# A change to a kernel

A Trainium2 kernel in Tile. Each change is traced through the code before it is run; then its result is given, and at the end why.

## The inputs

From the reference program:

~~~python
D_MODEL = 2048
BATCH = 1
SEQ = 256
DEPTH = 1
W_RWKV = D_MODEL // 4
HEAD_DIM_RWKV = 64
N_HEADS_RWKV = W_RWKV // HEAD_DIM_RWKV
LORA_DECAY = 64
LORA_ICLR = 64
LORA_VRES = 32
LORA_GATE = 128
RWKV_GN_EPS = 64e-5
W_GDN = D_MODEL // 4
HEAD_DIM_GDN = 128
N_HEADS_GDN = W_GDN // HEAD_DIM_GDN
CONV_WIDTH = 4
GDN_CHUNK = 64
W_DIFF = D_MODEL // 2
HEAD_DIM_DIFF = 64
N_HEADS_DIFF = W_DIFF // (2 * HEAD_DIM_DIFF)
Q_BLOCK = 128
RWKV_COLS = 3 * W_RWKV + LORA_DECAY + LORA_ICLR + LORA_GATE
GDN_COLS = 4 * W_GDN + 2 * N_HEADS_GDN
DIFF_COLS = 3 * W_DIFF
N_IN = RWKV_COLS + GDN_COLS + DIFF_COLS
MIX_WIDTH = W_RWKV + W_GDN + W_DIFF
FFN_HIDDEN = -(-8 * D_MODEL // (3 * 256)) * 256
NORM_EPS = 1e-6
kernel_name = "hybrid_rwkv7_gdn_diffattn_block"
_first_inputs = setup_inputs
_narrow_inputs = setup_inputs
~~~

## The kernel

This version passes the check below. Parts that the changes do not touch are left out, as marked.

~~~python
from contextlib import ExitStack
import numpy as np
import concourse.bass as bass
import concourse.tile as tile
from concourse import mybir
F32 = mybir.dt.float32
F32R = mybir.dt.float32r
AF = mybir.ActivationFunctionType
ALU = mybir.AluOpType
AX = mybir.AxisListType
PSUM = bass.MemoryType.PSUM
P = 128
T = 256
D = 2048
KT = D // P
H_RW, N_RW = 8, 64
H_G = 4
H_D = 8
FFN = 5632
NH = FFN // P
COL_RW = 0
COL_G = 1792
COL_D = 3848
EPS = 1e-6
GN_EPS = 64e-5
CDEC = float(np.exp(-0.5))
OSPLIT = 8
TOKB = 4
NORM_AT = 8
AY = 2
WARM = 5
AHEAD = 2
FIRST = 8
PARTS = (12, 8, 8, 8, 8)
SEVEN = (1, 3, 5)
START = ((0, 1), (1, 1)) + tuple((k, 2) for k in range(2, 16, 2))
SET_NLE = "natural_log_exp_and_others"
SET_SIG = "sigmoid_and_others"
SET_SILU = "silu_and_others"
VCOLS = {}
def _vec_layout():
    off = 0
    for name, n in (
        ("attn_w", 16), ("ffn_w", 16), ("mu", 14), ("w0", 4), ("a0", 4), ("k_k", 4), ("k_a", 4),
        ("r_k", 4), ("ln_w", 4), ("ln_b", 4), ("conv", 48), ("qn", 1), ("kn", 1), ("gn", 1),
        ("sub", 1), ("lq1", 1), ("lk1", 1), ("lq2", 1), ("lk2", 1), ("alog", 4), ("dtb", 4),
    ):
        VCOLS[name] = (off, n)
        off += n
    return off
NV = _vec_layout()
CCOLS = {}
def _constants():
    parts = []
    off = 0
    def add(name, a):
        nonlocal off
        CCOLS[name] = (off, a.shape[1])
        off += a.shape[1]
        parts.append(a.astype(np.float32))
# ... lines 61 to 73 left out
    add("eps", np.tile(np.array([[EPS, GN_EPS, np.log(P ** -0.5)]]), (P, 1)))
    return np.ascontiguousarray(np.concatenate(parts, 1))
CONST = _constants()
EYE32 = np.ascontiguousarray(np.tile(np.eye(32, dtype=np.float32).reshape(1, 32, 32), (64, 1, 1)))
class Queue:
    def __init__(self, tc, eng):
        self.tc, self.eng, self.on, self.last = tc, eng, False, None
    def __getattr__(self, name):
        call = getattr(self.eng, name)
        def queued(*a, **kw):
            r = call(*a, **kw)
            ins = getattr(r, "ins", r)
            if self.on:
                if self.last is not None:
                    self.tc.add_manual_dep(
                        ins, self.last.name,
                        mybir.DependencyInfo(mybir.DependencyClass.NoSync, mybir.DependencyReason.DATA),
                        reason="order of the source")
                self.last = ins
            return r
        return queued
class Acts:
    def __init__(self, tc, eng):
        self.tc, self.nc, self.eng = tc, tc.nc, eng
        self.cur, self.pre, self.members = None, None, []
    def _dep(self, frm, to):
        self.tc.add_manual_dep(
            frm, to.name,
            mybir.DependencyInfo(mybir.DependencyClass.NoSync, mybir.DependencyReason.DATA),
            reason="table window")
    def window(self, name):
        if name == self.cur:
            return
        ins = self.nc.scalar.preload_act_table_set(name)
        ins = getattr(ins, "ins", ins)
        for m in self.members:
            self._dep(ins, m)
        if self.pre is not None:
            self._dep(ins, self.pre)
        self.cur, self.pre, self.members = name, ins, []
    def __call__(self, out, in_, func, **kw):
        r = self.eng.activation(out, in_, func, **kw)
        i = getattr(r, "ins", r)
        self._dep(i, self.pre)
        self.members.append(i)
        return r
def trunk(tc, A, out, dbg=None):
    nc = tc.nc
    V, S, G, TE = Queue(tc, nc.vector), Queue(tc, nc.scalar), nc.gpsimd, Queue(tc, nc.tensor)
    act = Acts(tc, S)
    def show(name, ap):
        if dbg is not None:
            dbg(tc, name, ap)
    def pool(name, bufs=1, side="left", space=None):
        kw = {} if space is None else {"space": space}
        if space is None:
            kw["side"] = side
        cm = tc.tile_pool(name=name, bufs=bufs, **kw)
        return cm, cm.__enter__()
    def close(cm):
        cm.__exit__(None, None, None)
    cm_const, pc = pool("const")
# ... lines 136 to 139 left out
    def nm(s):
        uid[0] += 1
        return f"{s}_{uid[0]}"
    def mmbank():
        return mm_pool.tile([P, 512], F32, tag="mm", name=nm("mm"))
    def rwbank():
        return rw_ps.tile([P, 512], F32, tag="rw", name=nm("rw"))
    tog = [0, 0]
    def gdbank(i=None):
        if i is None:
            tog[1] ^= 1
            i = tog[1]
        return gd_ps.tile([P, 512], F32, tag=f"gd{i}", name=nm("gd"))
    def anybank():
        tog[0] ^= 1
        return rwbank() if tog[0] else gdbank()
    cst = pc.tile([P, CONST.shape[1]], F32, name="cst")
    vec = pc.tile([P, NV], F32, name="vec")
    def C(name):
        o, n = CCOLS[name]
        return cst[:, o:o + n]
    def vcol(name, j=0, n=1):
        o, _ = VCOLS[name]
        return vec[:, o + j:o + j + n]
    ident = C("ident")
    eps_c = C("eps")[:, 0:1]
    gneps_c = C("eps")[:, 1:2]
    lnsc_c = C("eps")[:, 2:3]
    drv = pc.tile([P, 64], F32, name="drv")
# ... lines 169 to 172 left out
    ones1 = pc.tile([P, P], F32R, name="ones1")
    rst = pc.tile([P, 12], F32, name="rst")
    rs1, lnr1, rsq64, ss2, rs2 = rst[:, 0:2], rst[:, 2:4], rst[:, 4:6], rst[:, 6:8], rst[:, 8:10]
    ssq = pc.tile([P, 8], F32, name="ssq")
    cm_raw, p_raw = pool("raw", 4)
    cm_hi, p_hi = pool("hi", 4)
    cm_lo, p_lo = pool("lo", 4)
    LA = 3
    units = []
    def unit(w, cols, k0, nk):
        wv = w.rearrange("(k p) c -> p k c", p=P)
        units.append(([wv[:, k0:k0 + nk, c:c + n] for c, n in cols], nk, [n for _, n in cols]))
        return len(units) - 1
    raws, staged = {}, {}
    state = {"fetched": 0, "next": 0}
    def fetch_upto(i):
        while state["fetched"] <= min(i, len(units) - 1):
# ... lines 190 to 192 left out
            if u < 2 * len(START):
                raw = p_x.tile([P, 1024], F32, tag="raw", name=nm("raw"), bufs=FIRST + 1)
            else:
                raw = p_raw.tile([P, 1024], F32, tag="raw", name=nm("raw"))
# ... lines 197 to 202 left out
    def stage_upto(i):
        fetch_upto(min(i + FIRST - LA, 2 * len(START) - 1))
        fetch_upto(i)
        while state["next"] <= min(i, len(units) - 1):
            u = state["next"]
            srcs, nk, ns = units[u]
            n = sum(ns)
            hi = p_hi.tile([P, 1024], F32R, tag="hi", name=nm("hi"))
            lo = p_lo.tile([P, 1024], F32R, tag="lo", name=nm("lo"))
            r, h, l = raws.pop(u), hi[:, :nk * n], lo[:, :nk * n]
            S.copy(h, r)
            V.tensor_tensor(l, r, h.bitcast(F32), op=ALU.subtract)
            staged[u] = (h.rearrange("p (k c) -> p k c", c=n), l.rearrange("p (k c) -> p k c", c=n))
            state["next"] += 1
    def take(u):
        stage_upto(u + LA)
        return staged.pop(u)
    w_in, w_out, w_fi, w_fo = A["w_in"], A["w_out"], A["w_ffn_in"], A["w_ffn_out"]
    def chunk(w, col, k0=0, k1=KT, koff=0):
        return [(unit(w, [(col, 512)], koff + k, 2), k, 2) for k in range(k0, k1, 2)]
    plan = {"rk": [], "lora": []}
# ... lines 224 to 226 left out
    for name, col in (("rr", 0), ("rv", 1024)):
        plan[name] = chunk(w_in, col)
    for i, name in ((3, "gz"), (0, "gq"), (1, "gk"), (2, "gv")):
        plan[name] = chunk(w_in, COL_G + 512 * i)
# ... lines 231 to 238 left out
    jobs = []
    def spawn(gen, steps=0):
        jobs.append(gen)
        for _ in range(steps):
            advance(gen)
        return gen
    def advance(gen):
        if gen not in jobs:
            return False
        try:
            next(gen)
            return True
        except StopIteration:
            jobs.remove(gen)
            return False
    def finish(gen):
        while gen in jobs:
            tick()
    def tick():
        for g in list(jobs):
            advance(g)
    def after(first, then):
        first, then = getattr(first, "ins", first), getattr(then, "ins", then)
        act._dep(then, first)
    def products(banks, ul, i, xs, n=512, parts=False):
        u, k0, nk = ul[i]
        wh, wl = take(u)
        if parts:
            seq = [(t, k, p_) for k in range(nk) for p_ in range(3) for t in range(2)]
        else:
            seq = [(t, k, p_) for t in range(2) for k in range(nk) for p_ in (0, 2, 1)]
        seen = [0, 0]
        for t, k, p_ in seq:
            seen[t] += 1
            xh, xl = xs(k0 + k)
            state["mm"] = TE.matmul(banks[t][:, 0:n], lhsT=(xl if p_ == 1 else xh)[:, t * P:(t + 1) * P],
                                    rhs=(wl if p_ == 2 else wh)[:, k, :], start=(i == 0 and seen[t] == 1),
                                    stop=(i == len(ul) - 1 and seen[t] == 3 * nk))
    def proj(ul, xs):
        banks = [mmbank(), mmbank()]
        for i in range(len(ul)):
            products(banks, ul, i, xs)
            tick()
        return banks
    def rsq(out_, in_, scale=1.0, bias=None, b2=None):
        act(out_, in_, AF.Ln, scale=scale, bias=eps_c[:in_.shape[0]] if bias is None else bias)
        if b2 is None:
            act(out_, out_, AF.Exp, scale=-0.5)
        else:
            act(out_, out_, AF.Exp, scale=-0.5, bias=b2)
    cm_hT, p_hT = pool("hT")
    hTh = p_hT.tile([P, KT, T], F32R, name="hTh")
    hTl = p_hT.tile([P, KT, T], F32R, name="hTl")
    cm_l, p_l = pool("lora")
    lora = p_l.tile([P, 512], F32, name="lora")
    glora = p_l.tile([P, 512], F32, name="glora")
    xs1 = p_l.tile([P, T], F32, name="xs1")
    def hx(k):
        return hTh[:, k, :], hTl[:, k, :]
# ... lines 298 to 302 left out
    for _ in range(WARM):
# ... lines 304 to 306 left out
    def load_x():
        xTs = {}
        def fetch_x(q):
            if q < len(START):
                k0, n = START[q]
                xTs[q] = p_x.tile([P, 2, T], F32, tag="xT", name=nm("xT"), bufs=FIRST // 2 + 1)
                (nc.sync if q else nc.scalar).dma_start(xTs[q][:, 0:n, :], xT_in[:, k0:k0 + n, :])
                fetch_upto(2 * q + 1)
        for q in range(FIRST // 2):
            fetch_x(q)
        for q, (k0, n) in enumerate(START):
            fetch_x(q + FIRST // 2)
            xT = xTs.pop(q)
            xsq = p_x.tile([P, 2, T], F32, tag="xsq", name=nm("xsq"), bufs=2)
            for j in range(n):
                k = k0 + j
                S.activation(hTh[:, k, :], xT[:, j, :], AF.Copy, scale=vcol("attn_w", k))
                V.scalar_tensor_tensor(hTl[:, k, :], xT[:, j, :], vcol("attn_w", k), hTh[:, k, :].bitcast(F32),
                                       op0=ALU.mult, op1=ALU.subtract)
            act(xsq[:, 0:n, :], xT[:, 0:n, :], AF.Square)
            for j in range(n):
# ... lines 328 to 332 left out
        nc.sync.dma_start(cst, A["const"])
        yield
        nc.sync.dma_start(lora[0:64, :], A["w_lora_b"])
        nc.sync.dma_start(lora[64:128, :], A["a_lora_b"])
        nc.sync.dma_start(glora, A["g_lora_b"])
    def first_norm():
        b = rwbank()
# ... lines 340 to 343 left out
        act(rs1, lnr1, AF.Exp, scale=-0.5)
        V.tensor_tensor(rsq64, rs1, rs1, op=ALU.mult)
# ... lines 346 to 376 left out
    sgx = prq.tile([P, T], F32, name="sgx")
    bon = prq.tile([P, 4, T], F32, name="bon")
    Yt = prq.tile([P, 2, 512], F32, name="Yt")
    gns = prq.tile([P, 2, 32], F32, name="gns")
    cm_rw, pr = pool("rwp")
    KKR = pr.tile([P, 4, 4, 2, 64], F32, name="KKR")
    AH = pr.tile([P, 4, 2, 4, 128], F32, name="AH")
    KBt = pr.tile([P, 3, 4, 128], F32, name="KBt")
    VU = pr.tile([P, 4, 8, 64], F32, name="VU")
    XT = pr.tile([P, 32, 64], F32, name="XT")
    Pm = pr.tile([P, 32, 32], F32, name="Pm")
# ... lines 388 to 391 left out
    Sbd = pr.tile([P, 4, 128], F32, name="Sbd")
    PC = pr.tile([P, 4, 4], F32, name="PC")
    stmp = pr.tile([P, 4, 64], F32, name="stmp")
    cm_re, pe = pool("rwe", side="right")
    rT = pe.tile([P, 4, T], F32, name="rT")
    kT = pe.tile([P, 4, T], F32, name="kT")
    vT = pe.tile([P, 4, T], F32, name="vT")
    cs = pe.tile([P, 4, T], F32, name="cs")
    Pr = pe.tile([P, 4, 4, 65], F32, name="Pr")
    Pi = pe.tile([P, 4, T], F32, name="Pi")
    aT = pe.tile([P, 4, T], F32, name="aT")
    kk = pe.tile([P, 4, T], F32, name="kk")
    tmp4 = pe.tile([P, 4, T], F32, name="tmp4")
    KB = pe.tile([P, 4, 4, 2, 64], F32, name="KB")
# ... lines 406 to 414 left out
    def tokens(banks, n=512):
        res = []
        for t in range(2):
            tk = p_tok.tile([P, 512], F32, tag="tok", name=nm("tok"), bufs=TOKB)
            S.activation(tk[:, 0:n], banks[t][:, 0:n], AF.Copy, scale=rs1[:, t:t + 1])
            res.append(tk)
        return res
    def turned(toks, i, bank):
        for j in range(2):
            for t in range(2):
                TE.transpose(bank[:, j * T + t * P:j * T + (t + 1) * P],
                             toks[t][:, (2 * i + j) * P:(2 * i + j + 1) * P], ident)
        return bank
    def shift_evac(bank, j, ct, dst):
        src = bank[:, j * T:(j + 1) * T]
        S.activation(dst, src, AF.Copy, scale=omu[:, ct:ct + 1])
        V.scalar_tensor_tensor(dst[:, 1:T], src[:, 0:T - 1], vcol("mu", ct), dst[:, 1:T],
                               op0=ALU.mult, op1=ALU.add)
    def v16(t):
        return t.rearrange("p a (c t) -> p (a c) t", t=64)
# ... lines 435 to 456 left out
    def fill_rw(scr):
        for bl in range(2):
            nc.scalar.dma_start(scr[32 * bl:32 * bl + 32].rearrange("c s t -> s c t"),
                                AHf[64 + 32 * bl:96 + 32 * bl, :, 64 + 32 * bl:96 + 32 * bl])
    def drain_rw(scr2):
        for bl in range(2):
            nc.scalar.dma_start(XT[64 + 32 * bl:96 + 32 * bl, :, 32 * bl:32 * bl + 32],
                                scr2[32 * bl:32 * bl + 32].rearrange("c s t -> s c t"))
# ... lines 465 to 487 left out
        act(Pi, cs, AF.Exp, scale=CDEC)
# ... lines 489 to 507 left out
    def rw_ka():
        for ct in range(4):
            V.tensor_scalar(tmp4[:, ct, :], aT[:, ct, :], vcol("k_a", ct), oka[:, ct:ct + 1],
                            op0=ALU.mult, op1=ALU.add)
        V.tensor_tensor(kT, kT, tmp4, op=ALU.mult)
        yield
        V.tensor_tensor(KBv[:, :, 0, :], v16(kT), v16(Pi), op=ALU.mult)
        V.tensor_tensor(aT, kk, aT, op=ALU.mult)
        yield
        V.tensor_tensor(KKRv[:, :, 1, :], v16(kk), PrV[:, :, 0:64], op=ALU.mult)
        V.scalar_tensor_tensor(KBv[:, :, 1, :], v16(aT), -1.0, v16(Pi), op0=ALU.mult, op1=ALU.mult)
# ... lines 519 to 571 left out
    def rw_recur():
# ... lines 573 to 590 left out
        def hh(par, hp):
            return 2 * hp + par
        def read(c, which, rows):
            b = rwbank()
            for hp in range(4):
                if c > 0:
                    TE.matmul(b[rows, hp * P:(hp + 1) * P], lhsT=KKR[:, hp, c, which, :], rhs=Sbd[:, hp, :],
                              start=(hp == 0), stop=False, skip_group_check=True)
            for h in range(8):
                TE.matmul(b[rows, h * 64:(h + 1) * 64], lhsT=AH[:, c, h % 2, h // 2, 64 * which:64 * which + 64],
                          rhs=VU[:, c, h, :], start=(c == 0 and h == 0), stop=True, skip_group_check=True)
            return b[rows, :]
        up = slice(64, 128)
        for c in range(4):
            yield
            b = read(c, 1, up)
            RH = pr.tile([P, 8, 64], F32, tag="RH", name=nm("RH"), bufs=1)
# ... lines 608 to 634 left out
    def await_(key):
        while key not in ready:
            yield
        return ready.pop(key)
    def rw_job():
        yield from rw_k((yield from await_("rk")))
        yield from rw_lora((yield from await_("lora")))
        yield from rw_ka()
        yield from rw_r((yield from await_("rr")))
        fs = spawn(forward_sub(64, fill_rw, drain_rw, Fa, Fx, Ft, 2))
        yield from rw_v((yield from await_("rv")))
        ready["rw_v"] = True
        while fs in jobs:
            yield
        yield from rw_recur()
# ... lines 650 to 660 left out
    qkv = pg.tile([P, 12, T], F32, name="qkv")
    zs = pg.tile([P, 2, 512], F32, name="zs")
# ... lines 663 to 666 left out
    def conv(toks, ct0):
        for i in range(2):
            yield
            b = turned(toks, i, gdbank())
            for j in range(2):
                ct = ct0 + 2 * i + j
                src = b[:, j * T:(j + 1) * T]
                acc = pg.tile([P, T], F32, tag="cacc", name=nm("cacc"), bufs=2)
# ... lines 675 to 685 left out
    mixh_a = p_mixrg.tile([P, 8, T], F32R, name="mixh_a")
    mixl_a = p_mixrg.tile([P, 8, T], F32R, name="mixl_a")
    cm_d, pd_ = pool("diff")
    cm_g2, pg2 = pool("gdn2", side="right")
    vtok = pg2.tile([P, 2, 4, 128], F32, name="vtok")
    NT = pg2.tile([P, 2, 4, 128], F32, name="NT")
    AT = pg2.tile([P, 2, 4, 128], F32, name="AT")
    ET = pg2.tile([P, 2, 4, 128], F32, name="ET")
    XG = pg2.tile([P, 8, 128], F32, name="XG")
    XN = pg2.tile([P, 8, 64], F32, name="XN")
    PG = pg2.tile([P, 8, 64], F32, name="PG")
    kdec = pg2.tile([P, 4, 128], F32, name="kdec")
    egc = pg2.tile([P, 4, 128], F32, name="egc")
    sm = pg2.tile([P, 8, 8], F32, name="sm")
    rso = pg2.tile([P, 2, 4], F32, name="rso")
    S1 = ET[:, 0, :, :]
    RG = ET[:, 1, :, :]
# ... lines 703 to 710 left out
    def rw_post():
        for t in range(2):
# ... lines 713 to 717 left out
            sq = p_mixrg.tile([P, 512], F32, tag="sq", name=nm("sq"), bufs=1)
# ... lines 719 to 723 left out
        for i in range(2):
            yield
            b = turned([Yt[:, t, :] for t in range(2)], i, rwbank())
            y2 = p_mixrg.tile([P, 512], F32, tag="y2", name=nm("y2"), bufs=1)
# ... lines 728 to 742 left out
    def gdn_front():
        V.tensor_tensor(ax, ab[:, :, 0:4], vcol("dtb", 0, 4).unsqueeze(1).to_broadcast([P, 2, 4]), op=ALU.add)
        act(ex, ax, AF.Abs)
        act(ex, ex, AF.Exp, scale=-1.0)
        act(ex, ex, AF.Ln, bias=1.0)
        V.scalar_tensor_tensor(sp, ax, 0.0, ex, op0=ALU.max, op1=ALU.add)
        V.tensor_tensor(gg, sp, negA.unsqueeze(1).to_broadcast([P, 2, 4]), op=ALU.mult)
        act(beta, ab[:, :, 4:8], AF.Exp, scale=-1.0)
        V.tensor_scalar(beta, beta, 1.0, None, op0=ALU.add)
        V.reciprocal(beta, beta)
        V.tensor_scalar(nbeta, beta, -1.0, None, op0=ALU.mult)
        def squares(i):
            sq = pg2.tile([P, 512], F32, tag="gsq", name=nm("gsq"), bufs=2)
            sqh = pg2.tile([P, 512], F32R, tag="gsqh", name=nm("gsqh"), bufs=1)
            sql = pg2.tile([P, 512], F32R, tag="gsql", name=nm("gsql"), bufs=1)
            act(sq, qkv[:, 2 * i:2 * i + 2, :].rearrange("p a t -> p (a t)"), AF.Square)
            S.copy(sqh, sq)
            V.tensor_tensor(sql, sq, sqh.bitcast(F32), op=ALU.subtract)
            return sq, sqh, sql
        def l2(i, sqs):
            sq, sqh, sql = sqs
            x2 = qkv[:, 2 * i:2 * i + 2, :].rearrange("p a t -> p (a t)")
            b = gdbank()
            TE.matmul(b, lhsT=ones1, rhs=sqh, start=True, stop=False)
            TE.matmul(b, lhsT=ones1, rhs=sql, start=False, stop=True)
            rsq(sq, b, b2=lnsc_c if i < 2 else None)
            V.tensor_tensor(x2, x2, sq, op=ALU.mult)
# ... lines 770 to 809 left out
        def fill_g(scr):
            for bl in range(4):
                r = slice(32 * bl, 32 * bl + 32)
                nc.scalar.dma_start(scr[8 * bl:8 * bl + 8].rearrange("c s t -> s c t"), NTf[r, :, r])
        def drain_g(scr2):
            for bl in range(4):
                r = slice(32 * bl, 32 * bl + 32)
                nc.scalar.dma_start(XG[r, :, r], scr2[8 * bl:8 * bl + 8].rearrange("c s t -> s c t"))
# ... lines 818 to 840 left out
    def gdn_final():
# ... lines 842 to 879 left out
        for c in range(2):
# ... lines 881 to 908 left out
            sq = pg2.tile([P, 512], F32, tag="gsq", name=nm("gsq"), bufs=2)
# ... lines 910 to 927 left out
    def diff_evac(j, banks, res):
        qns = []
        for t in range(2):
# ... lines 931 to 934 left out
            qn = p_tok.tile([P, 512], F32, tag="tok", name=nm("qn"), bufs=TOKB)
            ss = pd_.tile([P, 8], F32, tag="dss", name=nm("dss"), bufs=2)
# ... lines 937 to 953 left out
    def attention(g, qT, kT_, v_):
        for i in range(2):
            nk = 1 if i == 0 else 2
            W = nk * P
            mask = C("maskD")[:, P:2 * P] if i == 0 else C("maskD")
            s = [pdr.tile([P, 4, T], F32, tag=f"s{m}", name=nm("s"), bufs=1) for m in range(2)]
            st = pdr.tile([P, 2, 4, 4], F32, tag="st", name=nm("st"), bufs=2)
# ... lines 961 to 992 left out
            for k in range(nk):
# ... lines 994 to 996 left out
                pt = pdr.tile([P, 4, P], F32, tag=f"pt{k}", name=nm("pt"), bufs=1)
# ... lines 998 to 1005 left out
            on = pdr.tile([P, 4, P], F32, tag="on", name=nm("on"), bufs=1)
# ... lines 1007 to 1026 left out
    def load_x2():
        for n in range(4):
            for t in range(2):
                nc.sync.dma_start(x2[t][:, 512 * n:512 * (n + 1)], x_in[t][:, 512 * n:512 * (n + 1)])
                yield
    R = {}
    def side_job():
# ... lines 1034 to 1037 left out
        while rp in jobs:
# ... lines 1039 to 1042 left out
        x2 = [p_x2.tile([P, D], F32, name=f"xr{t}") for t in range(2)]
        p_x2.tile([P, 40], F32, name="gap")
        R["dr"], pdr = pool("diffr", side="right")
        mixh_d = pdr.tile([P, 8, T], F32R, name="mixh_d")
        mixl_d = pdr.tile([P, 8, T], F32R, name="mixl_d")
# ... lines 1048 to 1053 left out
    x2 = pdr = mixh_d = mixl_d = None
    sj = spawn(side_job(), 1)
    for g in range(2):
        ops = []
        for j in range(3):
            banks = proj(plan["d", g, j], hx)
            if j == 2:
                res = pd_.tile([P, 2, 512], F32, tag="dv", name=nm("dv"), bufs=2)
            else:
                res = pd_.tile([P, 4, T], F32, tag=f"dqk{j}", name=nm("dqk"), bufs=2)
# ... lines 1064 to 1066 left out
    def mixs(k):
        if k < 8:
            return mixh_a[:, k, :], mixl_a[:, k, :]
        return mixh_d[:, k - 8, :], mixl_d[:, k - 8, :]
    def until(key):
        while key not in ready:
            tick()
# ... lines 1074 to 1092 left out
    for key in ("oA", "oB"):
        if key == "oB":
            finish(sj)
        for n in range(4):
            banks = proj(plan[key, n], mixs)
            for t in range(2):
                o = x2[t][:, 512 * n:512 * (n + 1)]
                V.tensor_tensor(o, o, banks[t], op=ALU.add)
                if key == "oB":
                    junk = p_tok.tile([P, 512], F32, tag="tok", name=nm("junk"), bufs=TOKB)
# ... lines 1103 to 1106 left out
    act(rs2, ss2, AF.Ln, scale=1.0 / D, bias=eps_c)
    act(rs2, rs2, AF.Exp, scale=-0.5)
# ... lines 1109 to 1114 left out
    cm_f, pf = pool("ffn")
    act.window(SET_SILU)
    out_v = out.rearrange("(t p) d -> t p d", p=P)
    V.on = S.on = TE.on = True
    NS = len(SEVEN)
    sums_h = pf.tile([P, NS, 4, P], F32R, name="sums_h")
    sums_l = pf.tile([P, NS, 4, P], F32R, name="sums_l")
    dif_h = pf.tile([P, KT // 2 - NS, 2, P], F32R, name="dif_h")
    dif_l = pf.tile([P, KT // 2 - NS, 2, P], F32R, name="dif_l")
    wv_i = w_fi.rearrange("(k p) c -> p k c", p=P)
    wv_o = w_fo.rearrange("(k p) c -> p k c", p=P)
    queue = []
    def plan_in(c):
        ul = []
        for q in range(KT // 2):
            srcs = [[wv_i[:, k, c * 512:(c + 1) * 512], wv_i[:, k, FFN + c * 512:FFN + (c + 1) * 512]]
                    for k in (2 * q, 2 * q + 1)]
            queue.append(("S" if q in SEVEN else "N", srcs))
            ul.append((len(queue) - 1, q))
        return ul
    def plan_out(n, h0, nh):
        ul = []
        for k in range(0, nh, 2):
            queue.append(("P", [[wv_o[:, h0 + k + j, 512 * n:512 * (n + 1)] for j in range(2)]]))
            ul.append((len(queue) - 1, k))
        return ul
    work = []
    h0 = 0
    for pi, nh in enumerate(PARTS):
        ins_ = [None if h0 + c == 0 else plan_in((h0 + c) // 4) for c in range(0, nh, 4)]
        work.append((nh, ins_, [plan_out(n, h0, nh) for n in range(4)]))
        h0 += nh
    turn = {"raw": 0, "hi": 0, "lo": 0}
    homes = {"raw": (p_raw, F32, AHEAD), "hi": (p_hi, F32R, 4), "lo": (p_lo, F32R, 4)}
    def buf(kind):
        first, dt, more = homes[kind]
        turn[kind] += 1
        if turn[kind] % 2:
            return first.tile([P, 1024], dt, tag=kind, name=nm(kind))
        return pf.tile([P, 1024], dt, tag=kind, name=nm(kind), bufs=more)
    loaded, ready_w = {}, {}
    at = {"load": 0, "stage": 0}
    def load_upto(i):
        while at["load"] <= min(i, len(queue) - 1):
            tiles = []
            for two in queue[at["load"]][1]:
                r = buf("raw")
                for j, src in enumerate(two):
                    nc.sync.dma_start(r[:, 512 * j:512 * (j + 1)], src)
                tiles.append(r)
            loaded[at["load"]] = tiles
            at["load"] += 1
    def split(r, n=1024):
        h, l = buf("hi"), buf("lo")
        S.copy(h[:, 0:n], r[:, 0:n])
        return h, l, lambda: V.tensor_tensor(l[:, 0:n], r[:, 0:n], h[:, 0:n].bitcast(F32), op=ALU.subtract)
    def half(hl, j):
        return hl[0][:, 512 * j:512 * (j + 1)], hl[1][:, 512 * j:512 * (j + 1)]
    def stage(i):
        load_upto(i + 2)
        while at["stage"] <= min(i, len(queue) - 1):
            u = at["stage"]
            kind, r = queue[u][0], loaded.pop(u)
            if kind != "S":
                parts_ = [split(t) for t in r]
                for x in parts_:
                    x[2]()
                ready_w[u] = [half(x, j) for x in parts_ for j in range(2)]
            else:
                b11, b12 = r[0][:, 0:512], r[0][:, 512:1024]
                b22 = r[1][:, 512:1024]
                s1, s0 = split(r[1]), split(r[0], 512)
                ta = pf.tile([P, 1024], F32, tag="ta", name=nm("ta"), bufs=1)
                tb = pf.tile([P, 2, 512], F32, tag="tb", name=nm("tb"), bufs=1)
                V.tensor_tensor(ta[:, 0:512], b22, b12, op=ALU.subtract)
                V.tensor_tensor(ta[:, 512:1024], ta[:, 0:512], b11, op=ALU.add)
                s0[2]()
                s1[2]()
                sa = split(ta)
                V.tensor_tensor(tb, r[1].rearrange("p (a c) -> p a c", c=512),
                                ta[:, 512:1024].unsqueeze(1).to_broadcast([P, 2, 512]), op=ALU.subtract)
                sb = split(tb.rearrange("p a c -> p (a c)"))
                sa[2]()
                sb[2]()
                ready_w[u] = {"b11": half(s0, 0), "b21": half(s1, 0), "b22": half(s1, 1), "t3": half(sa, 0),
                              "t2": half(sa, 1), "t4": half(sb, 0), "t1": half(sb, 1)}
            at["stage"] += 1
    def triple(bank, a, w, start, stop):
        for n, (x, y) in enumerate(((a[0], w[0]), (a[0], w[1]), (a[1], w[0]))):
            TE.matmul(bank, lhsT=x, rhs=y, start=start and n == 0, stop=stop and n == 2)
    def tok_half(k, t):
        return hTh[:, k, t * P:(t + 1) * P], hTl[:, k, t * P:(t + 1) * P]
    def ext_job():
        for q in range(KT // 2):
            x = pf.tile([P, 1024], F32, tag="ta", name=nm("xa"), bufs=1)[:, 0:2 * T].rearrange("p (k t) -> p k t", t=T)
            s_ = pf.tile([P, 2, 512], F32, tag="tb", name=nm("xs"), bufs=1)[:, 0, :].rearrange("p (k t) -> p k t", t=P)
            V.tensor_tensor(x, hTh[:, 2 * q:2 * q + 2, :].bitcast(F32), hTl[:, 2 * q:2 * q + 2, :].bitcast(F32),
                            op=ALU.add)
            if q in SEVEN:
                i = SEVEN.index(q)
                a11, a21, a12, a22 = x[:, 0, 0:P], x[:, 0, P:T], x[:, 1, 0:P], x[:, 1, P:T]
                V.tensor_tensor(s_[:, 0, :], a21, a22, op=ALU.add)
                V.tensor_tensor(s_[:, 2, :], a11, a21, op=ALU.subtract)
                V.tensor_tensor(s_[:, 1, :], s_[:, 0, :], a11, op=ALU.subtract)
                V.tensor_tensor(s_[:, 3, :], a12, s_[:, 1, :], op=ALU.subtract)
                h_, l_ = sums_h[:, i], sums_l[:, i]
            else:
                i = [k for k in range(KT // 2) if k not in SEVEN].index(q)
                s_ = s_[:, 0:2, :]
                V.tensor_tensor(s_, x[:, :, 0:P], x[:, :, P:T], op=ALU.subtract)
                h_, l_ = dif_h[:, i], dif_l[:, i]
            S.copy(h_, s_)
            V.tensor_tensor(l_, s_, h_.bitcast(F32), op=ALU.subtract)
            yield
    def hid_cols(sgs, c):
        for i in range(2):
            yield
            b = gdbank(1)
            turned(sgs, i, b)
            h_ = hh_[:, 4 * c + 2 * i:4 * c + 2 * i + 2, :].rearrange("p a t -> p (a t)")
            l_ = hl_[:, 4 * c + 2 * i:4 * c + 2 * i + 2, :].rearrange("p a t -> p (a t)")
            S.copy(h_, b)
            V.tensor_tensor(l_, b, h_.bitcast(F32), op=ALU.subtract)
    def first_pair(ul):
        ug, uu = ul
        bg = proj(ug, hx)
        sgs = []
        for t in range(2):
            sg = pf.tile([P, 512], F32, tag=f"sg{t}", name=nm("sg"), bufs=1)
            act(sg, bg[t], AF.Silu, scale=rs2[:, t:t + 1])
            sgs.append(sg)
        banks = [mmbank(), mmbank()]
        for i in range(len(uu)):
            if i == len(uu) - 1:
                stage(0)
            products(banks, uu, i, hx)
            tick()
        for t in range(2):
            V.tensor_tensor(sgs[t], sgs[t], banks[t], op=ALU.mult)
        return sgs
    def pair(ul):
        p2, p5, p4, p3 = mmbank(), mmbank(), mmbank(), mmbank()
        p1, p6 = rwbank(), rwbank()
        p7 = gdbank(0)
        s_units = [q for _, q in ul if q in SEVEN]
        n_units = [q for _, q in ul if q not in SEVEN]
        for i, (u, q) in enumerate(ul):
            stage(u + 1)
            w = ready_w.pop(u)
            k0, k1 = 2 * q, 2 * q + 1
            first, last = i == 0, i == len(ul) - 1
            if q in SEVEN:
                e = SEVEN.index(q)
                s1, s2, s3, s4 = [(sums_h[:, e, j, :], sums_l[:, e, j, :]) for j in range(4)]
                f7, l7 = q == s_units[0], q == s_units[-1]
                triple(p1, tok_half(k0, 0), w["b11"], f7, l7)
                triple(p2, tok_half(k1, 0), w["b21"], first, last)
                triple(p3, s4, w["b22"], first, last)
                triple(p7, s3, w["t3"], f7, l7)
                triple(p6, s2, w["t2"], f7, l7)
                triple(p5, s1, w["t1"], first, last)
                triple(p4, tok_half(k1, 1), w["t4"], first, last)
            else:
                e = [k for k in range(KT // 2) if k not in SEVEN].index(q)
                for bank, a, col in ((p2, 0, 0), (p5, 1, 1), (p4, 1, 0), (p3, 2, 1)):
                    for j, k in enumerate((k0, k1)):
                        x = (dif_h[:, e, j, :], dif_l[:, e, j, :]) if a == 2 else tok_half(k, a)
                        triple(bank, x, w[2 * j + col], first and j == 0, last and j == 1)
            tick()
            if q == s_units[-1]:
                c11 = pf.tile([P, 512], F32, tag="sg0", name=nm("sg"), bufs=1)
                u2 = pf.tile([P, 512], F32, tag="u2", name=nm("u2"), bufs=1)
                u3 = pf.tile([P, 512], F32, tag="sg1", name=nm("sg"), bufs=1)
                S.copy(c11, p1)
                V.tensor_tensor(u2, c11, p6, op=ALU.add)
                V.tensor_tensor(u3, u2, p7, op=ALU.add)
        c22 = pf.tile([P, 512], F32, tag="c22", name=nm("c22"), bufs=1)
        V.tensor_tensor(c11, c11, p2, op=ALU.add)
        V.tensor_tensor(c22, u3, p5, op=ALU.add)
        V.tensor_tensor(u2, u2, p5, op=ALU.add)
        V.tensor_tensor(u3, u3, p4, op=ALU.add)
        V.tensor_tensor(u2, u2, p3, op=ALU.add)
        act(c11, c11, AF.Silu, scale=rs2[:, 0:1])
        act(u3, u3, AF.Silu, scale=rs2[:, 1:2])
        V.tensor_tensor(c11, c11, u2, op=ALU.mult)
        V.tensor_tensor(u3, u3, c22, op=ALU.mult)
        return [c11, u3]
    for pi, (nh, ins_, outs_) in enumerate(work):
        hh_ = pf.tile([P, PARTS[0], T], F32R, tag="hidh", name=nm("hidh"), bufs=1)
        hl_ = pf.tile([P, PARTS[0], T], F32R, tag="hidl", name=nm("hidl"), bufs=1)
        for c, ul in enumerate(ins_):
            if ul is None:
                ej = spawn(ext_job())
                sgs = first_pair(plan["first"])
                finish(ej)
            else:
                sgs = pair(ul)
            spawn(hid_cols(sgs, c))
        for n in range(4):
            banks = [mmbank(), mmbank()]
            ul = outs_[n]
            for i, (u, k0) in enumerate(ul):
                stage(u + 1)
                w = ready_w.pop(u)
                for t in range(2):
                    for j in range(2):
                        a = [h[:, k0 + j, t * P:(t + 1) * P] for h in (hh_, hl_)]
                        triple(banks[t], a, w[j], i == 0 and j == 0, i == len(ul) - 1 and j == 1)
                tick()
            for t in range(2):
                o = x2[t][:, 512 * n:512 * (n + 1)]
                V.scalar_tensor_tensor(o, banks[t], rs2[:, t:t + 1], o, op0=ALU.mult, op1=ALU.add)
                if pi == len(work) - 1:
                    nc.scalar.dma_start(out_v[t][:, 512 * n:512 * (n + 1)], o)
    for cm in (cm_f, R["x2"], cm_hT, cm_lo, cm_hi, cm_raw, cm_gdp, cm_rwp, cm_mm, cm_const):
        close(cm)
def _lay(inputs):
    f = {k: np.asarray(v) for k, v in inputs.items()}
    def cols(a):
        return np.ascontiguousarray(a).reshape(-1, P).T
    def pad64(a):
        return np.concatenate([a.reshape(-1), np.zeros(64, a.dtype)]).reshape(P, 1)
    parts = {
        "attn_w": cols(f["attn_norm_w"][0]), "ffn_w": cols(f["ffn_norm_w"][0]),
        "mu": cols(f["mu_rwkv"][0]), "w0": cols(f["rwkv_w0"][0]), "a0": cols(f["rwkv_a0"][0]),
        "k_k": cols(f["rwkv_k_k"][0]), "k_a": cols(f["rwkv_k_a"][0]),
        "r_k": cols(f["rwkv_r_k"][0].reshape(-1)), "ln_w": cols(f["rwkv_ln_w"][0]),
        "ln_b": cols(f["rwkv_ln_b"][0]),
        "conv": f["gdn_conv_w"][0].reshape(4, 12, P).transpose(2, 1, 0).reshape(P, 48),
        "qn": np.tile(f["diff_q_norm_w"][0], 2).reshape(P, 1),
        "kn": np.tile(f["diff_k_norm_w"][0], 2).reshape(P, 1),
        "gn": f["gdn_norm_w"][0].reshape(P, 1), "sub": f["diff_subln_w"][0].reshape(P, 1),
        "lq1": pad64(f["diff_lambda_q1"][0]), "lk1": pad64(f["diff_lambda_k1"][0]),
        "lq2": pad64(f["diff_lambda_q2"][0]), "lk2": pad64(f["diff_lambda_k2"][0]),
        "alog": np.tile(f["gdn_A_log"][0].reshape(1, 4), (P, 1)),
        "dtb": np.tile(f["gdn_dt_bias"][0].reshape(1, 4), (P, 1)),
    }
    vecs = np.ascontiguousarray(np.concatenate([parts[n] for n in VCOLS], 1))
    return {
        "x": f["x"][0], "xT": f["x"][0].T, "w_in": f["w_in"][0], "w_out": f["w_out"][0], "w_ffn_in": f["w_ffn_in"][0],
        "w_ffn_out": f["w_ffn_out"][0], "w_lora_b": f["rwkv_w_lora_b"][0],
        "a_lora_b": f["rwkv_a_lora_b"][0], "g_lora_b": f["rwkv_g_lora_b"][0],
        "vecs": vecs, "const": CONST, "eye32": EYE32,
    }
def kernel(**inputs):
# ... lines 1360 to 1363 left out
    for name, a in _lay(inputs).items():
        a = np.ascontiguousarray(a)
        arrays[f"in_{name}"] = a
        aps[name] = nc.dram_tensor(f"in_{name}", a.shape, mybir.dt.from_np(a.dtype), kind="ExternalInput").ap()
    out = nc.dram_tensor("out_0", (T, D), F32, kind="ExternalOutput").ap()
# ... lines 1369 to 1373 left out
~~~

## The check

Each version is built for the chip and then run in the instruction-level simulator with its race detector on. The run must end, and the outputs must be finite and agree with the reference within bounds. A version can fail by a data race, a semaphore race, a deadlock, NaN or inf, wrong values, a read of memory that it has not written, or a refusal by the build. The simulator fills memory that was never written with NaN and refuses most reads of bytes that still belong to an earlier tile. Tile gives a tile its slot at its first write; tiles of one tag take their slots in the order in which the code first writes them, while other ready work may be reordered; a deadlock over slots is found when the kernel is built.

## Change 1, to the kernel above

~~~diff
--- before.py
+++ after.py
@@ -29,10 +29,10 @@
 NORM_AT = 8
 AY = 2
 WARM = 5
-AHEAD = 2
+TILES = {"raw": 1, "hi": 4, "lo": 4}
 FIRST = 8
-PARTS = (12, 8, 8, 8, 8)
-SEVEN = (1, 3, 5)
+GROUPS = (1, 2, 2, 2, 2, 2)
+SEVEN = (0, 2, 4, 6)
 START = ((0, 1), (1, 1)) + tuple((k, 2) for k in range(2, 16, 2))
 SET_NLE = "natural_log_exp_and_others"
 SET_SIG = "sigmoid_and_others"
@@ -153,18 +153,14 @@
     def anybank():
         tog[0] ^= 1
         return rwbank() if tog[0] else gdbank()
-    cst = pc.tile([P, CONST.shape[1]], F32, name="cst")
+    ident = pc.tile([P, P], F32, name="ident")
     vec = pc.tile([P, NV], F32, name="vec")
     def C(name):
         o, n = CCOLS[name]
-        return cst[:, o:o + n]
+        return cst[:, o - P:o - P + n]
     def vcol(name, j=0, n=1):
         o, _ = VCOLS[name]
         return vec[:, o + j:o + j + n]
-    ident = C("ident")
-    eps_c = C("eps")[:, 0:1]
-    gneps_c = C("eps")[:, 1:2]
-    lnsc_c = C("eps")[:, 2:3]
     drv = pc.tile([P, 64], F32, name="drv")
     omu, oka, qw8, sw8, nlam, negA = (drv[:, 0:14], drv[:, 14:18], drv[:, 18:19], drv[:, 19:20],
                                       drv[:, 20:21], drv[:, 21:25])
@@ -293,6 +289,10 @@
     lora = p_l.tile([P, 512], F32, name="lora")
     glora = p_l.tile([P, 512], F32, name="glora")
     xs1 = p_l.tile([P, T], F32, name="xs1")
+    cst = p_l.tile([P, CONST.shape[1] - P], F32, name="cst")
+    eps_c = C("eps")[:, 0:1]
+    gneps_c = C("eps")[:, 1:2]
+    lnsc_c = C("eps")[:, 2:3]
     def hx(k):
         return hTh[:, k, :], hTl[:, k, :]
     cm_x, p_x = pool("xp", side="right")
@@ -330,7 +330,8 @@
                 stage_upto(2 * q + 1)
             if q:
                 yield
-        nc.sync.dma_start(cst, A["const"])
+        nc.sync.dma_start(cst, A["const"][:, P:])
+        nc.sync.dma_start(ident, A["const"][:, 0:P])
         yield
         nc.sync.dma_start(lora[0:64, :], A["w_lora_b"])
         nc.sync.dma_start(lora[64:128, :], A["a_lora_b"])
@@ -1138,24 +1139,33 @@
             queue.append(("P", [[wv_o[:, h0 + k + j, 512 * n:512 * (n + 1)] for j in range(2)]]))
             ul.append((len(queue) - 1, k))
         return ul
-    work = []
-    h0 = 0
-    for pi, nh in enumerate(PARTS):
-        ins_ = [None if h0 + c == 0 else plan_in((h0 + c) // 4) for c in range(0, nh, 4)]
-        work.append((nh, ins_, [plan_out(n, h0, nh) for n in range(4)]))
-        h0 += nh
+    seq = []
+    c0 = 0
+    for gi, ng in enumerate(GROUPS):
+        for j in range(ng):
+            seq.append(("in", gi, j, None if c0 + j == 0 else plan_in(c0 + j)))
+            if gi:
+                before = GROUPS[gi - 1]
+                for n in range(4 * j // ng, 4 * (j + 1) // ng):
+                    seq.append(("out", gi - 1, n, plan_out(n, 4 * (c0 - before), 4 * before)))
+        c0 += ng
+    for n in range(4):
+        seq.append(("out", gi, n, plan_out(n, 4 * (c0 - ng), 4 * ng)))
     turn = {"raw": 0, "hi": 0, "lo": 0}
-    homes = {"raw": (p_raw, F32, AHEAD), "hi": (p_hi, F32R, 4), "lo": (p_lo, F32R, 4)}
+    homes = {"raw": (p_raw, F32), "hi": (p_hi, F32R), "lo": (p_lo, F32R)}
     def buf(kind):
-        first, dt, more = homes[kind]
+        first, dt = homes[kind]
+        i = turn[kind] % (4 + TILES[kind])
         turn[kind] += 1
-        if turn[kind] % 2:
+        if i < 4:
             return first.tile([P, 1024], dt, tag=kind, name=nm(kind))
-        return pf.tile([P, 1024], dt, tag=kind, name=nm(kind), bufs=more)
+        return pf.tile([P, 1024], dt, tag=kind, name=nm(kind), bufs=TILES[kind])
     loaded, ready_w = {}, {}
-    at = {"load": 0, "stage": 0}
-    def load_upto(i):
-        while at["load"] <= min(i, len(queue) - 1):
+    at = {"load": 0, "stage": 0, "raw": 0, "cooked": 0, "used": 0}
+    def need(u):
+        return {"P": 1, "N": 2, "S": 4}[queue[u][0]]
+    def load():
+        while at["load"] < len(queue) and at["raw"] + len(queue[at["load"]][1]) <= 4 + TILES["raw"]:
             tiles = []
             for two in queue[at["load"]][1]:
                 r = buf("raw")
@@ -1164,41 +1174,50 @@
                 tiles.append(r)
             loaded[at["load"]] = tiles
             at["load"] += 1
+            at["raw"] += len(tiles)
+    def take_f(u):
+        while at["stage"] < len(queue) and (at["stage"] <= u or
+                                            at["cooked"] + need(at["stage"]) - at["used"] <= 4 + TILES["hi"]):
+            stage_one()
+        at["used"] += need(u)
+        return ready_w.pop(u)
     def split(r, n=1024):
         h, l = buf("hi"), buf("lo")
         S.copy(h[:, 0:n], r[:, 0:n])
         return h, l, lambda: V.tensor_tensor(l[:, 0:n], r[:, 0:n], h[:, 0:n].bitcast(F32), op=ALU.subtract)
     def half(hl, j):
         return hl[0][:, 512 * j:512 * (j + 1)], hl[1][:, 512 * j:512 * (j + 1)]
-    def stage(i):
-        load_upto(i + 2)
-        while at["stage"] <= min(i, len(queue) - 1):
-            u = at["stage"]
-            kind, r = queue[u][0], loaded.pop(u)
-            if kind != "S":
-                parts_ = [split(t) for t in r]
-                for x in parts_:
-                    x[2]()
-                ready_w[u] = [half(x, j) for x in parts_ for j in range(2)]
-            else:
-                b11, b12 = r[0][:, 0:512], r[0][:, 512:1024]
-                b22 = r[1][:, 512:1024]
-                s1, s0 = split(r[1]), split(r[0], 512)
-                ta = pf.tile([P, 1024], F32, tag="ta", name=nm("ta"), bufs=1)
-                tb = pf.tile([P, 2, 512], F32, tag="tb", name=nm("tb"), bufs=1)
-                V.tensor_tensor(ta[:, 0:512], b22, b12, op=ALU.subtract)
-                V.tensor_tensor(ta[:, 512:1024], ta[:, 0:512], b11, op=ALU.add)
-                s0[2]()
-                s1[2]()
-                sa = split(ta)
-                V.tensor_tensor(tb, r[1].rearrange("p (a c) -> p a c", c=512),
-                                ta[:, 512:1024].unsqueeze(1).to_broadcast([P, 2, 512]), op=ALU.subtract)
-                sb = split(tb.rearrange("p a c -> p (a c)"))
-                sa[2]()
-                sb[2]()
-                ready_w[u] = {"b11": half(s0, 0), "b21": half(s1, 0), "b22": half(s1, 1), "t3": half(sa, 0),
-                              "t2": half(sa, 1), "t4": half(sb, 0), "t1": half(sb, 1)}
-            at["stage"] += 1
+    def stage_one():
+        load()
+        u = at["stage"]
+        kind, r = queue[u][0], loaded.pop(u)
+        if kind != "S":
+            parts_ = [split(t) for t in r]
+            for x in parts_:
+                x[2]()
+            ready_w[u] = [half(x, j) for x in parts_ for j in range(2)]
+        else:
+            b11, b12 = r[0][:, 0:512], r[0][:, 512:1024]
+            b22 = r[1][:, 512:1024]
+            s0, s1 = split(r[0], 512), split(r[1])
+            ta = pf.tile([P, 1024], F32, tag="ta", name=nm("ta"), bufs=1)
+            tb = pf.tile([P, 2, 512], F32, tag="tb", name=nm("tb"), bufs=1)
+            V.tensor_tensor(ta[:, 0:512], b22, b12, op=ALU.subtract)
+            V.tensor_tensor(ta[:, 512:1024], ta[:, 0:512], b11, op=ALU.add)
+            s0[2]()
+            s1[2]()
+            sa = split(ta)
+            V.tensor_tensor(tb, r[1].rearrange("p (a c) -> p a c", c=512),
+                            ta[:, 512:1024].unsqueeze(1).to_broadcast([P, 2, 512]), op=ALU.subtract)
+            sb = split(tb.rearrange("p a c -> p (a c)"))
+            sa[2]()
+            sb[2]()
+            ready_w[u] = {"b11": half(s0, 0), "b21": half(s1, 0), "b22": half(s1, 1), "t3": half(sa, 0),
+                          "t2": half(sa, 1), "t4": half(sb, 0), "t1": half(sb, 1)}
+        at["stage"] += 1
+        at["raw"] -= len(r)
+        at["cooked"] += need(u)
+        load()
     def triple(bank, a, w, start, stop):
         for n, (x, y) in enumerate(((a[0], w[0]), (a[0], w[1]), (a[1], w[0]))):
             TE.matmul(bank, lhsT=x, rhs=y, start=start and n == 0, stop=stop and n == 2)
@@ -1207,7 +1226,7 @@
     def ext_job():
         for q in range(KT // 2):
             x = pf.tile([P, 1024], F32, tag="ta", name=nm("xa"), bufs=1)[:, 0:2 * T].rearrange("p (k t) -> p k t", t=T)
-            s_ = pf.tile([P, 2, 512], F32, tag="tb", name=nm("xs"), bufs=1)[:, 0, :].rearrange("p (k t) -> p k t", t=P)
+            s_ = pf.tile([P, 512], F32, tag="u2", name=nm("xs"), bufs=1).rearrange("p (k t) -> p k t", t=P)
             V.tensor_tensor(x, hTh[:, 2 * q:2 * q + 2, :].bitcast(F32), hTl[:, 2 * q:2 * q + 2, :].bitcast(F32),
                             op=ALU.add)
             if q in SEVEN:
@@ -1223,16 +1242,18 @@
                 s_ = s_[:, 0:2, :]
                 V.tensor_tensor(s_, x[:, :, 0:P], x[:, :, P:T], op=ALU.subtract)
                 h_, l_ = dif_h[:, i], dif_l[:, i]
+            yield
             S.copy(h_, s_)
             V.tensor_tensor(l_, s_, h_.bitcast(F32), op=ALU.subtract)
             yield
-    def hid_cols(sgs, c):
+    def hid_cols(ab_, hid, c):
+        for x, y in ab_:
+            V.tensor_tensor(x, x, y, op=ALU.mult)
         for i in range(2):
             yield
             b = gdbank(1)
-            turned(sgs, i, b)
-            h_ = hh_[:, 4 * c + 2 * i:4 * c + 2 * i + 2, :].rearrange("p a t -> p (a t)")
-            l_ = hl_[:, 4 * c + 2 * i:4 * c + 2 * i + 2, :].rearrange("p a t -> p (a t)")
+            turned([x for x, _ in ab_], i, b)
+            h_, l_ = [t[:, 4 * c + 2 * i:4 * c + 2 * i + 2, :].rearrange("p a t -> p (a t)") for t in hid]
             S.copy(h_, b)
             V.tensor_tensor(l_, b, h_.bitcast(F32), op=ALU.subtract)
     def first_pair(ul):
@@ -1245,22 +1266,20 @@
             sgs.append(sg)
         banks = [mmbank(), mmbank()]
         for i in range(len(uu)):
-            if i == len(uu) - 1:
-                stage(0)
             products(banks, uu, i, hx)
+            if i == len(uu) - 4:
+                load()
+            if i == len(uu) - 2:
+                stage_one()
             tick()
-        for t in range(2):
-            V.tensor_tensor(sgs[t], sgs[t], banks[t], op=ALU.mult)
-        return sgs
+        return list(zip(sgs, banks))
     def pair(ul):
-        p2, p5, p4, p3 = mmbank(), mmbank(), mmbank(), mmbank()
+        p2, p3, p5, p4 = mmbank(), mmbank(), mmbank(), mmbank()
         p1, p6 = rwbank(), rwbank()
         p7 = gdbank(0)
         s_units = [q for _, q in ul if q in SEVEN]
-        n_units = [q for _, q in ul if q not in SEVEN]
         for i, (u, q) in enumerate(ul):
-            stage(u + 1)
-            w = ready_w.pop(u)
+            w = take_f(u)
             k0, k1 = 2 * q, 2 * q + 1
             first, last = i == 0, i == len(ul) - 1
             if q in SEVEN:
@@ -1276,7 +1295,7 @@
                 triple(p4, tok_half(k1, 1), w["t4"], first, last)
             else:
                 e = [k for k in range(KT // 2) if k not in SEVEN].index(q)
-                for bank, a, col in ((p2, 0, 0), (p5, 1, 1), (p4, 1, 0), (p3, 2, 1)):
+                for bank, a, col in ((p2, 0, 0), (p3, 2, 1), (p5, 1, 1), (p4, 1, 0)):
                     for j, k in enumerate((k0, k1)):
                         x = (dif_h[:, e, j, :], dif_l[:, e, j, :]) if a == 2 else tok_half(k, a)
                         triple(bank, x, w[2 * j + col], first and j == 0, last and j == 1)
@@ -1290,42 +1309,40 @@
                 V.tensor_tensor(u3, u2, p7, op=ALU.add)
         c22 = pf.tile([P, 512], F32, tag="c22", name=nm("c22"), bufs=1)
         V.tensor_tensor(c11, c11, p2, op=ALU.add)
+        V.tensor_tensor(u2, u2, p3, op=ALU.add)
+        act(c11, c11, AF.Silu, scale=rs2[:, 0:1])
         V.tensor_tensor(c22, u3, p5, op=ALU.add)
         V.tensor_tensor(u2, u2, p5, op=ALU.add)
         V.tensor_tensor(u3, u3, p4, op=ALU.add)
-        V.tensor_tensor(u2, u2, p3, op=ALU.add)
-        act(c11, c11, AF.Silu, scale=rs2[:, 0:1])
         act(u3, u3, AF.Silu, scale=rs2[:, 1:2])
-        V.tensor_tensor(c11, c11, u2, op=ALU.mult)
-        V.tensor_tensor(u3, u3, c22, op=ALU.mult)
-        return [c11, u3]
-    for pi, (nh, ins_, outs_) in enumerate(work):
-        hh_ = pf.tile([P, PARTS[0], T], F32R, tag="hidh", name=nm("hidh"), bufs=1)
-        hl_ = pf.tile([P, PARTS[0], T], F32R, tag="hidl", name=nm("hidl"), bufs=1)
-        for c, ul in enumerate(ins_):
+        return [(c11, u2), (u3, c22)]
+    hids = []
+    for what, gi, j, ul in seq:
+        if what == "in":
+            if j == 0:
+                hids.append([pf.tile([P, 8, T], F32R, tag=tag, name=nm(tag), bufs=2) for tag in ("hidh", "hidl")])
             if ul is None:
                 ej = spawn(ext_job())
-                sgs = first_pair(plan["first"])
+                ab_ = first_pair(plan["first"])
                 finish(ej)
             else:
-                sgs = pair(ul)
-            spawn(hid_cols(sgs, c))
-        for n in range(4):
+                ab_ = pair(ul)
+            spawn(hid_cols(ab_, hids[gi], j))
+        else:
+            hh_, hl_ = hids[gi]
             banks = [mmbank(), mmbank()]
-            ul = outs_[n]
             for i, (u, k0) in enumerate(ul):
-                stage(u + 1)
-                w = ready_w.pop(u)
+                w = take_f(u)
                 for t in range(2):
-                    for j in range(2):
-                        a = [h[:, k0 + j, t * P:(t + 1) * P] for h in (hh_, hl_)]
-                        triple(banks[t], a, w[j], i == 0 and j == 0, i == len(ul) - 1 and j == 1)
+                    for jj in range(2):
+                        a = [h[:, k0 + jj, t * P:(t + 1) * P] for h in (hh_, hl_)]
+                        triple(banks[t], a, w[jj], i == 0 and jj == 0, i == len(ul) - 1 and jj == 1)
                 tick()
             for t in range(2):
-                o = x2[t][:, 512 * n:512 * (n + 1)]
+                o = x2[t][:, 512 * j:512 * (j + 1)]
                 V.scalar_tensor_tensor(o, banks[t], rs2[:, t:t + 1], o, op0=ALU.mult, op1=ALU.add)
-                if pi == len(work) - 1:
-                    nc.scalar.dma_start(out_v[t][:, 512 * n:512 * (n + 1)], o)
+                if gi == len(GROUPS) - 1:
+                    nc.scalar.dma_start(out_v[t][:, 512 * j:512 * (j + 1)], o)
     for cm in (cm_f, R["x2"], cm_hT, cm_lo, cm_hi, cm_raw, cm_gdp, cm_rwp, cm_mm, cm_const):
         close(cm)
 def _lay(inputs):
~~~

### Trace

1. The hunks in order.
 - Constants: `AHEAD`/`PARTS` become `TILES`/`GROUPS`; `SEVEN` becomes (0, 2, 4, 6).
 - `cst` loses its first 128 columns and moves from pool `const` to pool `lora`; `ident` becomes its own [P, P] tile in `const`; `C()` subtracts P.
 - `load_x`: two DMAs fill `cst` and `ident`.
 - Planning: `work` becomes the flat `seq`, with out-jobs one group behind.
 - Buffers: `buf` rotates four tiles of the first pool, then `TILES[kind]` of `pf`.
 - Loading and staging are gated by counts: `load`, `take_f`, `stage_one`.
 - `ext_job`: `s_` moves to tag `u2`, with an added yield.
 - The gating multiplies move into `hid_cols`.
 - `pair`: bank and add order change.
 - Main loop: `hids` uses tags `hidh`/`hidl` at 8 blocks, bufs=2.

2. Plan counts. GROUPS sums to 11, and 11·4 = 44 = NH. For gi=1, before=1, ng=2, c0=1: j=0 gives n 0..1 and j=1 gives n 2..3, with h0 = 4·(1−1) = 0 and nh = 4. For gi=2, c0=3, before=2: h0 = 4, nh = 8. The tail comes after c0=11, so 4·(11−2)=36, nh=8. Rows 0..43 are covered once. The leftover `gi`, `ng` are the last group's. `seq` is also local to `products`, harmlessly.

3. Is `queue` order equal to consumption order? Entries append in `seq` order and the main loop walks `seq` in order. Unit u is consumed in order, so `ready_w.pop(u)` matches.

4. Raw slots: 4 in `p_raw` and 1 in `pf`. `load` stops when `raw + len > 5`. N and S units carry 2 tiles, P carries 1. From zero: two S/N units load (4), a third would make 6. `stage_one` decrements after staging and then loads. At entry `loaded.pop(u)` needs unit u loaded: with raw=0, any unit fits, and `load` runs first. If raw holds only units at or after `stage`, `stage` itself is the first loaded. Fine. The rotation of period 5 uses pool tiles 0..3 then the `pf` one, so FIFO age per slot is five allocations; at most five are live. Earlier tiles of `p_raw` were released by the trunk's own staging.

5. Can the first FFN loads deadlock with the remaining trunk units? `plan["first"]` goes through `products` → `take(u)` → `stage_upto(u + LA)`. `load()` is placed after `products` i == len(uu)−4, where all units through u+3 = the last one are staged, provided `uu` holds the final units. So every old raw has its split written in the source before the new load. hi/lo: `p_hi` has 4 slots; at i = len−2, after `products` of len−2, only the last unit's hi is live, one slot. `stage_one` then stages unit 0. With 0 in SEVEN, unit 0 is kind S: four splits s0, s1, sa, sb, taking `p_hi` tiles 1..4. These rotate after the old tiles: old units len−4..len−1 hold the four slots. New s0 takes the slot of len−4, s1 of len−3, sa of len−2 (all used), sb of len−1, whose matmuls are not yet written in the source.

6. Does sb wait on a use written later? sb's split is `S.copy(h...)` into hi slot 4, needing release of unit len−1's hi, read by TE in `products(…, len−1)`. That TE work needs its hi/lo (staged earlier, ahead on S and V) and `banks`, which are held. With `V.on = S.on = TE.on = True` queue order is the source's. S blocks at sb's copy; V blocks at `sb[2]` or `sb`. TE's queue before `products(len−1)`: anything there needing S or V after sb? After `stage_one` comes `tick()`, which advances `ext_job` (V and S only). TE then issues products(len−1), with no dependence on later S/V. So TE proceeds and releases. The remaining point is Tile's release: it depends on all accessors, including those written later, and tile scheduling happens at exit, so a later accessor in source is possible. No cycle here.

7. Is `banks` for `uu` free? mm banks: `bg` two, read by the Silu activations earlier in S order; `banks` two. The pool size is in left-out lines; `pair` uses four at once in the passing code, so at least 4 exist.

8. `ta` and `ext_job`. `ext_job` uses `ta` bufs=1 for x, `u2` for `s_`. With stage_one(unit 0) also using `ta` and `tb`, interleaved. Now `ext_job` yields between the V writes and `S.copy(h_, s_)`. Per q: x is written and read, `s_` written, yield, copy and subtract, yield. Sixteen resumptions for 8 q. If `stage_one` allocates `ta` between, x is already fully read before the first yield (all reads of x are in the first half). `s_` is in `u2`, which `stage_one` does not touch. So interleaving is safe; `ta` in stage_one is last read in `sb`'s V subtract, before the next x. V is in order: that reader, and `sa`'s S copy, precede. The S copy of sa reads `ta` behind nothing from later V. Fine.

9. Does `ext_job` finish before `pair`? `finish(ej)` ticks until done. `ext_job` reads hTh from the norm and `first_pair` reads it too; neither writes it itself. How many ticks: proj over 8 units gives 8, uu gives 8, so about complete. The `sums_h` and `dif_h` sizes: NS = 4, KT//2−NS = 4; SEVEN.index in 0..3, complement (1,3,5,7) has 4.

10. `hid_cols` for chunk 0. `ab_` = (sgs, banks), and multiplication occurs at first advance. `spawn(hid_cols(...))` has steps=0, so the multiply waits for a `tick()`. `finish(ej)` runs before the spawn. Next `pair`: `p2, p3, p5, p4 = mmbank()×4` are tile() calls only; slots come at first write. In pair's loop, i=0: `take_f`, then triples write p1..p7 before `tick()`. The first writes of p2, p3, p5, p4 need mm slots. If mm has four slots, the previous four were bg×2 and banks×2. p2's write is first (p1 rw, then p2, p3...), taking the slots of bg0, bg1, then p5, p4 take banks0, banks1. Those are read by the `hid_cols` multiplies, written in source after the i=0 triples.

11. Is that a cycle? In i=0 S-unit order: p1, p2, p3, p7, p6, p5, p4. TE blocks at p5's write until V multiplies banks[0]. V's queue between: `take_f` staging in front of the triples: stages units while cooked + need − used ≤ 8. Unit 0 was staged (4), used 0; unit 1 is N (2) → 6; unit 2 is S (4) → 10 > 8, stop. So V work for units 0 and 1 precedes the multiply. Hi slots are 8: 4 in `p_hi`, 4 in `pf`. Unit 1's tiles take `pf` 0 and 1, first use, free. Then the multiply needs only sgs and banks, ready. `turned` of hid_cols comes after TE in source order. So V reaches the multiply without TE, TE resumes. Is the release visible? The multiply is traced after the p5 write, but the tile `banks[0]` gets a release that depends on all accessors. The scheduler allocates p5's slot when the release is processed; the multiply is ready V work. No cycle.

12. But SEVEN's S-unit first order: does `first`, q=0: p2, p3, p5, p4 order of first write equal slot order. Code order of writes in S: p2, p3, p5, p4 ; matches `p2, p3, p5, p4 = mmbank()` . Good.

13. Same question at later pairs: `ab_` = [(c11,u2),(u3,c22)] in SBUF. c11 tag `sg0`, bufs=1; u3 `sg1`; `u2`, `c22`. They live until `hid_cols` multiplies (u2, c22) and `turned` (c11, u3 via x). Next allocation of sg0/u2 is at `q == s_units[-1]`, q = 6, i = 6, after tick 7, while hid_cols takes ticks 1..3. Safe. For chunk 0: `ext_job` u2 done; sgs use sg0, sg1, done by then.

14. Between chunks out-jobs intervene. `seq` for gi=1 j=0: in, then out (0,0), (0,1), with ul of nh/2 = 2 units. hid_cols(chunk 0) must be traced before out 0 reads `hids[0]`: spawned before pair(1), which has 8 ticks; done. For gi=2 j=0: out of group 1 after pair(chunk 3): chunk 2's hid_cols done in 8 ticks. The tail: after the last pair (chunk 10, spawn), `seq` at that point. For gi=5, j=1: "in" then out(4,2), out(4,3), with 4 units each, 8 ticks; then out(5,·). hid_cols(10) needs 3 ticks. Good. For j=0 of the next group the out of the previous group's second half follows chunk's pair. Good.

15. `gdbank(1)` for hid_cols and `gdbank(0)` for p7; hid_cols during pair i≥0: `turned` writes gd1. Separate tags. p1, p6 read at q=6 by V; next pair's writes wait on V, no tie.

16. `hidh` bufs=2: group gi allocates at its j==0 while group gi−1 is being read; group gi−2 is read fully before, its outs ending in gi−1's seq. First write of group gi's tile comes in hid_cols later. Good. Group 0 uses 4 of 8 blocks and nh=4 reads only those.

17. Hi budget: S unit holds 4, N 2, P 1; total 8 by period-8 rotation. `take_f` raises `used` before the triples are traced, and later staging occurs at the next `take_f`, after those triples. When `stage <= u` is forced: cooked − used = 0 at that point or less than needed, always within 8. Old trunk hi occupancy at unit 0 was step 6. lo likewise.

18. S staging order: s0 then s1, then `s0[2]`, `s1[2]`. s0's l covers [:, 0:512], only half 0 read. t1..t4 unchanged; Strassen-Winograd sums still hold. p2/p5/p4/p3 in N use the same operand pairing; u2 = p1+p6, +p3 +p5; u3 = p1+p6+p7 +p4; c22 = u3+p5 taken before u3 is altered. Equal to the old result.

19. `f7` = q==0 with `first` true, `l7` = q==6, and q=7 is N, so `last` lies in the N branch: `last and j == 1`. p2..p4 stop there, p1 stops at 6. Good.

20. `cst` moved: `C(name)` offset o−P assumes ident comes first in CCOLS with 128 columns; line 61 is left out. `A["const"][:, 0:P]` relies on it. `ident = C("ident")` gone; any left-out C("ident") would yield a negative slice; the printed lines use `ident`. The definition follows pools raw/hi/lo/hT; `eps_c` is read earlier only inside functions. `lora` closes with `cm_l` on a left-out line; the last use of `eps_c` is `act(rs2, ss2, AF.Ln, ..., bias=eps_c)` just before `cm_f` opens, with lines 1109–1114 left out between. The final close list has `R["x2"], cm_hT` but not `cm_l`. If `cm_l` closes in 1109–1114, eps is safe; `hT` sits below it in the left stack. x2's side is unseen, and where `cm_l` closes cannot be told. Attention's `C("maskD")` read has the same dependence.

21. Space in pf, old against new per partition: hid 2·12·1 KiB = 24 → 2·2·8 = 32 KiB (+8). raw 2→1 tile: −4. sums/dif, old: sums 2·3·2 KiB = 12, dif 2·5·1 = 10, 22; new 16 + 8 = 24 (+2). Net +6 KiB. `const` shrinks by the `cst` width less 128 columns, freed if `lora` is closed by then; the size of masks is unseen (maskD alone is 1 KiB). That move plainly aims to pay this difference; the total cannot be formed from printed lines.

22. Other ordering risk: `products` at i=len−2 then `stage_one`: `loaded[0]` came from `load` at len−4, raws 4 tiles into `p_raw`. Units there already split. Fine. `take` inside `products(len−1)` calls `stage_upto`, nothing left.

23. Weighing: no printed line breaks. The riskiest accesses are chunk 0's banks read after `pair` has begun, closed by V reaching the multiplies without TE, and the sb slot behind the last trunk unit, closed by TE's independence. Residual doubt is space and the lifetime of `cst` in `lora`. The forecast is a pass, with a build refusal or deadlock as the alternatives.

Verdict before the run: it passes the check (chance of passing: 70 in 100).

### Result

The version passed the check.

## Why change 1 passed

A near version deadlocked:

~~~text
DeadlockException: Deadlock detected!
Tile raw_852_5041 (needed by I-5042, InstDMACopy from kernel.py::1173) is waiting for a slot of tag 'raw' of pool 'ffn' (bufs=1); all of that tag's slots are held by raw_824_4951.
Tile tb_819_4937 (needed by I-4945, InstTensorTensor from kernel.py::84) is waiting for a slot of tag 'tb' of pool 'ffn' (bufs=1); all of that tag's slots are held by xs_809_4915.
Tile raw_839_4988 (needed by I-4989, InstDMACopy from kernel.py::1173) is waiting for a slot of tag 'raw' of pool 'raw' (bufs=4); all of that tag's slots are held by raw_811_4921, raw_812_4924, raw_813_4927, raw_825_4954.
[cut]
~~~

From that version to this one:

~~~diff
--- before.py
+++ after.py
@@ -1227,5 +1227,5 @@
         for q in range(KT // 2):
             x = pf.tile([P, 1024], F32, tag="ta", name=nm("xa"), bufs=1)[:, 0:2 * T].rearrange("p (k t) -> p k t", t=T)
-            s_ = pf.tile([P, 2, 512], F32, tag="tb", name=nm("xs"), bufs=1)[:, 0, :].rearrange("p (k t) -> p k t", t=P)
+            s_ = pf.tile([P, 512], F32, tag="u2", name=nm("xs"), bufs=1).rearrange("p (k t) -> p k t", t=P)
             V.tensor_tensor(x, hTh[:, 2 * q:2 * q + 2, :].bitcast(F32), hTl[:, 2 * q:2 * q + 2, :].bitcast(F32),
                             op=ALU.add)
@@ -1267,7 +1267,9 @@
         banks = [mmbank(), mmbank()]
         for i in range(len(uu)):
-            if i == len(uu) - 1:
+            products(banks, uu, i, hx)
+            if i == len(uu) - 4:
+                load()
+            if i == len(uu) - 2:
                 stage_one()
-            products(banks, uu, i, hx)
             tick()
         return list(zip(sgs, banks))
~~~

The weak place is `ext_job`, which now yields between writing `s_` and its last readers, `S.copy(h_, s_)` and the subtract into `l_`, while `stage_one` runs from `first_pair` between ticks. One of the two repairs is `tag="u2"` for `s_`: `stage_one` takes `ta` and `tb`, never `u2`. `x` in `ta` is fully read before that yield.

The near version kept `s_` in `tb`, bufs=1. Its message says so: `tb_819_4937` waits for a slot held by `xs_809_4915`. `V.on = S.on = TE.on = True` makes each queue follow the source, so the `tb` subtract in `stage_one` stands on V before the `xs` subtract that would release the slot. The rule is code order plus one slot; the message confirms it. The `raw` waits are likely consequences.

The second hunk helps too. If both halves of `plan["first"]` have 8 units, the near call comes after 8 + 7 = 15 advances, odd, with `s_` live. The passing call comes after 8 + 6 = 14, when no `s_` is pending. Either edit alone is not run.

The kernel before the change also had `s_` in `tb`, but no yield inside its life.

On a chip. No chip run of this version is shown, and a pass in the simulator leaves that open.

The trace in hindsight. Step 8 decided it: "`s_` is in `u2`, which `stage_one` does not touch", with `x` read out before the yield. Two details of the trace are false, though neither changes a conclusion: in step 8 the last reader of `ta` in `stage_one` is `sa[2]`, which runs after the `tb` subtract and before `sb[2]`, and in step 15 `p1` is read by `S.copy(c11, p1)`, not on V. Step 23 named other places as riskiest, the banks of chunk 0 and the sb slot; both closures agree with the printed code.

Steps 5 and 9 rest on the unseen length of `plan["first"]`, step 10 on the unseen slot count of the mm pool, step 20 on where `cm_l` closes, and step 21 on the unformed space total. The pass settles those doubts for the build and simulator: the space sufficed and `cst` lived long enough.

To carry over. When a yield is put between a single-slot tile's write and its last read, list every tag that code run during the pause first writes; with queues pinned to source order, a shared tag there deadlocks if its new write stands on an engine before the read that would release the slot.
